# Layer-1 differential attention: both score maps of a head from one full-height matmul over zero-padded keys, with the key buffers moved and shared

A Trainium2 kernel in raw Bass, reviewed for correctness before it was run.

## The reference

~~~python
import math
import jax, jax.numpy as jnp
from jax import lax
import numpy as np
D_MODEL = 2048
BATCH = 1
SEQ = 256
DEPTH = 2
HEAD_DIM = 64
EPS = 1e-6
NEG = -1e30
A_WIDTH = D_MODEL // 2
A_BLOCKS = 16
A_BLOCK = A_WIDTH // A_BLOCKS
CONV_WIDTH = 4
RG_C = 8.0
B_HEADS = (D_MODEL // 2) // HEAD_DIM
B_WIDTH = B_HEADS * HEAD_DIM
DILATION_PAIRS = ((128, 1), (512, 4), (2048, 16))
EVEN_IN = 2 * A_WIDTH + 3 * B_WIDTH
EVEN_MIX = A_WIDTH + B_WIDTH
C_HEADS = D_MODEL // (2 * HEAD_DIM)
C_QK = HEAD_DIM
C_V = 2 * HEAD_DIM
ODD_IN = C_HEADS * (4 * C_QK + C_V)
ODD_MIX = C_HEADS * C_V
Q_BLOCK = 128
ROPE_THETA = 500000.0
ROT_DIM = HEAD_DIM // 4
D_FF = -(-8 * D_MODEL // (3 * 256)) * 256
N_EVEN = (DEPTH + 1) // 2
N_ODD = DEPTH // 2
kernel_name = "hybrid_rglru_dilated_diffattn_encoder"
def rms_norm(x, g):
    xf = x.astype(jnp.float32)
    y = xf * lax.rsqrt(jnp.mean(xf * xf, axis=-1, keepdims=True) + EPS)
    return (y * g.astype(jnp.float32)).astype(x.dtype)
def rope_tables(seq):
    pos = jnp.arange(seq, dtype=jnp.float32)
    inv = ROPE_THETA ** (-jnp.arange(0, ROT_DIM, 2, dtype=jnp.float32) / ROT_DIM)
    ang = pos[:, None] * inv[None, :]
    return jnp.cos(ang), jnp.sin(ang)
def apply_partial_rope(x, cos, sin):
    half = ROT_DIM // 2
    shp = (1, x.shape[1]) + (1,) * (x.ndim - 3) + (half,)
    c = cos.reshape(shp)
    s = sin.reshape(shp)
    x1 = x[..., :half].astype(jnp.float32)
    x2 = x[..., half:ROT_DIM].astype(jnp.float32)
    return jnp.concatenate([x1 * c - x2 * s, x2 * c + x1 * s,
                            x[..., ROT_DIM:].astype(jnp.float32)], axis=-1)
def _lin_combine(left, right):
    a_l, b_l = left
    a_r, b_r = right
    return a_l * a_r, a_r * b_l + b_r
def linear_scan(a, u, reverse):
    _, h = lax.associative_scan(_lin_combine, (a, u), reverse=reverse, axis=1)
    return h
def bidirectional_rglru(xc, w_r, b_r, w_i, b_i, lam):
    bsz, seq, _ = xc.shape
    xf = xc.astype(jnp.float32)
    xb = xf.reshape(bsz, seq, A_BLOCKS, A_BLOCK)
    r = jax.nn.sigmoid(jnp.einsum('bsne,dnef->dbsnf', xb, w_r.astype(jnp.float32)).reshape(2, bsz, seq, A_WIDTH)
                       + b_r.astype(jnp.float32)[:, None, None, :])
    i = jax.nn.sigmoid(jnp.einsum('bsne,dnef->dbsnf', xb, w_i.astype(jnp.float32)).reshape(2, bsz, seq, A_WIDTH)
                       + b_i.astype(jnp.float32)[:, None, None, :])
    log_a = -RG_C * r * jax.nn.softplus(-lam.astype(jnp.float32))[:, None, None, :]
    a = jnp.exp(log_a)
    u = jnp.sqrt(jnp.maximum(-jnp.expm1(2.0 * log_a), 0.0)) * (i * xf[None])
    h_fwd = linear_scan(a[0], u[0], reverse=False)
    h_bwd = linear_scan(a[1], u[1], reverse=True)
    return h_fwd + h_bwd
def dilated_branch(q, k, v, window, dilation):
    bsz, seq, nh, dh = q.shape
    half = window // (2 * dilation)
    blk = half
    L = seq // dilation
    nb = -(-L // blk)
    pad = nb * blk - L
    def by_residue(t):
        return t.reshape(bsz, L, dilation, nh, dh).transpose(0, 2, 1, 3, 4)
    def neighbours(t):
        tp = jnp.pad(t, ((0, 0), (0, 0), (blk, pad + blk), (0, 0), (0, 0)))
        tp = tp.reshape(bsz, dilation, nb + 2, blk, nh, dh)
        return jnp.concatenate([tp[:, :, :-2], tp[:, :, 1:-1], tp[:, :, 2:]], axis=3)
    qb = jnp.pad(by_residue(q), ((0, 0), (0, 0), (0, pad), (0, 0), (0, 0)))
    qb = qb.reshape(bsz, dilation, nb, blk, nh, dh)
    kb = neighbours(by_residue(k))
    vb = neighbours(by_residue(v))
    s = jnp.einsum('bdnqhe,bdnkhe->bdnhqk', qb, kb)
    rel = jnp.arange(3 * blk)[None, :] - blk - jnp.arange(blk)[:, None]
    band = jnp.abs(rel) <= half
    key_u = jnp.arange(nb)[:, None] * blk - blk + jnp.arange(3 * blk)[None, :]
    inrange = (key_u >= 0) & (key_u < L)
    valid = band[None, :, :] & inrange[:, None, :]
    s = jnp.where(valid[None, None, :, None, :, :], s, NEG)
    m = jnp.max(s, axis=-1, keepdims=True)
    p = jnp.exp(s - m)
    den = jnp.sum(p, axis=-1, keepdims=True)
    o = jnp.einsum('bdnhqk,bdnkhe->bdnqhe', p, vb) / den.transpose(0, 1, 2, 4, 3, 5)
    lse = (m + jnp.log(den))[..., 0].transpose(0, 1, 2, 4, 3)
    def back(t):
        t = t.reshape((bsz, dilation, nb * blk) + t.shape[4:])[:, :, :L]
        t = jnp.swapaxes(t, 1, 2)
        return t.reshape((bsz, seq) + t.shape[3:])
    return back(o), back(lse)
def dilated_mixture_attention(q, k, v):
    outs, lses = [], []
    for window, dilation in DILATION_PAIRS:
        o, l = dilated_branch(q, k, v, window, dilation)
        outs.append(o)
        lses.append(l)
    wts = jax.nn.softmax(jnp.stack(lses, axis=0), axis=0)
    return jnp.sum(wts[..., None] * jnp.stack(outs, axis=0), axis=0)
def even_mixer(h, w_in, conv_w, conv_b, w_r, b_r, w_i, b_i, lam, w_out, cos, sin):
    bsz, seq, _ = h.shape
    z = h @ w_in
    o1, o2, o3, o4 = A_WIDTH, 2 * A_WIDTH, 2 * A_WIDTH + B_WIDTH, 2 * A_WIDTH + 2 * B_WIDTH
    gate, xr, q, k, v = z[..., :o1], z[..., o1:o2], z[..., o2:o3], z[..., o3:o4], z[..., o4:]
    xc = lax.conv_general_dilated(
        xr, conv_w[:, None, :], window_strides=(1,),
        padding=[(CONV_WIDTH // 2, CONV_WIDTH - 1 - CONV_WIDTH // 2)],
        dimension_numbers=('NWC', 'WIO', 'NWC'), feature_group_count=A_WIDTH) + conv_b
    y_a = bidirectional_rglru(xc, w_r, b_r, w_i, b_i, lam) * jax.nn.gelu(gate.astype(jnp.float32))
    q = apply_partial_rope(q.reshape(bsz, seq, B_HEADS, HEAD_DIM), cos, sin) * (HEAD_DIM ** -0.5)
    k = apply_partial_rope(k.reshape(bsz, seq, B_HEADS, HEAD_DIM), cos, sin)
    v = v.reshape(bsz, seq, B_HEADS, HEAD_DIM).astype(jnp.float32)
    y_b = dilated_mixture_attention(q, k, v).reshape(bsz, seq, B_WIDTH)
    y = jnp.concatenate([y_a, y_b], axis=-1).astype(w_out.dtype)
    return y @ w_out
def diff_attention_mixer(h, w_in, lq1, lk1, lq2, lk2, subln, w_out, lam_init, cos, sin):
    bsz, seq, _ = h.shape
    z = h @ w_in
    qk_w = C_HEADS * 2 * C_QK
    q = z[..., :qk_w].reshape(bsz, seq, C_HEADS, 2, C_QK)
    k = z[..., qk_w:2 * qk_w].reshape(bsz, seq, C_HEADS, 2, C_QK)
    v = z[..., 2 * qk_w:].reshape(bsz, seq, C_HEADS, C_V).astype(jnp.float32)
    q = apply_partial_rope(q, cos, sin) * (C_QK ** -0.5)
    k = apply_partial_rope(k, cos, sin)
    f32 = jnp.float32
    lam = (jnp.exp(jnp.sum(lq1.astype(f32) * lk1.astype(f32)))
           - jnp.exp(jnp.sum(lq2.astype(f32) * lk2.astype(f32))) + lam_init)
    nq = seq // Q_BLOCK
    qb = jnp.swapaxes(q.reshape(bsz, nq, Q_BLOCK, C_HEADS, 2, C_QK), 0, 1)
    def block(qblk):
        s = jnp.einsum('bqhje,bkhje->bhjqk', qblk, k)
        p = jax.nn.softmax(s, axis=-1)
        att = p[:, :, 0] - lam * p[:, :, 1]
        return jnp.einsum('bhqk,bkhe->bqhe', att, v)
    o = jnp.swapaxes(lax.map(block, qb), 0, 1).reshape(bsz, seq, C_HEADS, C_V)
    o = rms_norm(o, subln) * (1.0 - lam_init)
    return o.reshape(bsz, seq, ODD_MIX).astype(w_out.dtype) @ w_out
def swiglu(h, w_gate, w_up, w_down):
    return (jax.nn.silu(h @ w_gate) * (h @ w_up)) @ w_down
def setup_inputs(seed: int = 0) -> dict:
    key = jax.random.key(seed)
    ks = iter(jax.random.split(key, 40))
    def nrm(shape, scale):
        return jax.random.normal(next(ks), shape, jnp.float32) * scale
    def gain(shape):
        return 1.0 + nrm(shape, 0.02)
    x = nrm((BATCH, SEQ, D_MODEL), 1.0)
    norm_mix_pre = gain((DEPTH, D_MODEL))
    norm_mix_post = gain((DEPTH, D_MODEL))
    norm_ffn_pre = gain((DEPTH, D_MODEL))
    norm_ffn_post = gain((DEPTH, D_MODEL))
    ev_w_in = nrm((N_EVEN, D_MODEL, EVEN_IN), D_MODEL ** -0.5)
    ev_conv_w = nrm((N_EVEN, CONV_WIDTH, A_WIDTH), CONV_WIDTH ** -0.5)
    ev_conv_b = nrm((N_EVEN, A_WIDTH), 0.02)
    ev_w_r = nrm((N_EVEN, 2, A_BLOCKS, A_BLOCK, A_BLOCK), A_BLOCK ** -0.5)
    ev_b_r = nrm((N_EVEN, 2, A_WIDTH), 0.02)
    ev_w_i = nrm((N_EVEN, 2, A_BLOCKS, A_BLOCK, A_BLOCK), A_BLOCK ** -0.5)
    ev_b_i = nrm((N_EVEN, 2, A_WIDTH), 0.02)
    a_c = jax.random.uniform(next(ks), (N_EVEN, 2, A_WIDTH), jnp.float32, 0.9, 0.999)
    base = a_c ** (1.0 / RG_C)
    ev_lam = jnp.log(base) - jnp.log1p(-base)
    ev_w_out = nrm((N_EVEN, EVEN_MIX, D_MODEL), EVEN_MIX ** -0.5)
    od_w_in = nrm((N_ODD, D_MODEL, ODD_IN), D_MODEL ** -0.5)
    od_lam_q1 = nrm((N_ODD, C_QK), 0.1)
    od_lam_k1 = nrm((N_ODD, C_QK), 0.1)
    od_lam_q2 = nrm((N_ODD, C_QK), 0.1)
    od_lam_k2 = nrm((N_ODD, C_QK), 0.1)
    od_subln = gain((N_ODD, C_V))
    od_w_out = nrm((N_ODD, ODD_MIX, D_MODEL), ODD_MIX ** -0.5)
    ffn_w_gate = nrm((DEPTH, D_MODEL, D_FF), D_MODEL ** -0.5)
    ffn_w_up = nrm((DEPTH, D_MODEL, D_FF), D_MODEL ** -0.5)
    ffn_w_down = nrm((DEPTH, D_FF, D_MODEL), D_FF ** -0.5)
    return {"x": x, "norm_mix_pre": norm_mix_pre, "norm_mix_post": norm_mix_post,
            "norm_ffn_pre": norm_ffn_pre, "norm_ffn_post": norm_ffn_post,
            "ev_w_in": ev_w_in, "ev_conv_w": ev_conv_w, "ev_conv_b": ev_conv_b,
            "ev_w_r": ev_w_r, "ev_b_r": ev_b_r, "ev_w_i": ev_w_i, "ev_b_i": ev_b_i,
            "ev_lam": ev_lam, "ev_w_out": ev_w_out,
            "od_w_in": od_w_in, "od_lam_q1": od_lam_q1, "od_lam_k1": od_lam_k1,
            "od_lam_q2": od_lam_q2, "od_lam_k2": od_lam_k2, "od_subln": od_subln,
            "od_w_out": od_w_out,
            "ffn_w_gate": ffn_w_gate, "ffn_w_up": ffn_w_up, "ffn_w_down": ffn_w_down}
def reference(x, norm_mix_pre, norm_mix_post, norm_ffn_pre, norm_ffn_post,
              ev_w_in, ev_conv_w, ev_conv_b, ev_w_r, ev_b_r, ev_w_i, ev_b_i, ev_lam, ev_w_out,
              od_w_in, od_lam_q1, od_lam_k1, od_lam_q2, od_lam_k2, od_subln, od_w_out,
              ffn_w_gate, ffn_w_up, ffn_w_down):
    seq = x.shape[1]
    cos, sin = rope_tables(seq)
    for layer in range(DEPTH):
        h = rms_norm(x, norm_mix_pre[layer])
        j = layer // 2
        if layer % 2 == 0:
            m = even_mixer(h, ev_w_in[j], ev_conv_w[j], ev_conv_b[j], ev_w_r[j], ev_b_r[j],
                           ev_w_i[j], ev_b_i[j], ev_lam[j], ev_w_out[j], cos, sin)
        else:
            lam_init = 0.8 - 0.6 * math.exp(-0.3 * layer)
            m = diff_attention_mixer(h, od_w_in[j], od_lam_q1[j], od_lam_k1[j], od_lam_q2[j],
                                     od_lam_k2[j], od_subln[j], od_w_out[j], lam_init, cos, sin)
        x = x + rms_norm(m.astype(x.dtype), norm_mix_post[layer])
        h = rms_norm(x, norm_ffn_pre[layer])
        f = swiglu(h, ffn_w_gate[layer], ffn_w_up[layer], ffn_w_down[layer])
        x = x + rms_norm(f.astype(x.dtype), norm_ffn_post[layer])
    return x
_drawn_inputs = setup_inputs
def setup_inputs(seed=0):
    import zlib
    import numpy as np
    out = dict(_drawn_inputs(seed))
    spreads = {}
    factors = {'norm_ffn_post': 3.466,
     'ev_b_r': 8.0,
     'ev_b_i': 8.0,
     'od_lam_k2': 3.777,
     'od_subln': 40.896,
     'od_lam_k1': 3.431}
    for name, (base, spread) in spreads.items():
        noise = np.random.default_rng([zlib.crc32(name.encode()), seed]).standard_normal(out[name].shape)
        drawn = base * np.exp(spread * noise) if base else spread * noise
        out[name] = __import__('jax').numpy.asarray(drawn.astype(out[name].dtype))
    for name, factor in factors.items():
        out[name] = (out[name] * factor).astype(out[name].dtype)
    return out
~~~

## The kernel before

This version passed the check below.

Parts that the change does not touch are left out, as marked.

~~~python
import math
from contextlib import ExitStack
import numpy as np
import concourse.bass as bass
from concourse import mybir
F32 = mybir.dt.float32
F32R = mybir.dt.float32r
BF16 = mybir.dt.bfloat16
ALU = mybir.AluOpType
ACT = mybir.ActivationFunctionType
AX = mybir.AxisListType
P = 128
T = 256
NT = T // P
D = 2048
KC = 512
KT = KC // P
NC = D // KC
EPS = 1e-6
NEG = -1e30
HD = 64
SCALE = HD ** -0.5
ROT = HD // 4
AW = D // 2
AT = AW // P
CONV = 4
DFF = -(-8 * D // (3 * 256)) * 256
NF = DFF // KC
CV = 2 * HD
LAM_INIT = 0.8 - 0.6 * math.exp(-0.3)
SCRATCH = 1024
RAW, HI, LO = 3, 4, 3
HI_LEAD, LO_LEAD = 3, 2
PAR_SLOT = 6
XP = T + CONV - 1
PAR = 3 * 2 * AT + (CONV + 1) * AT
C_LAM, C_BR, C_BI, C_CW, C_CB = 0, 2 * AT, 4 * AT, 6 * AT, 6 * AT + CONV * AT
HEADS_OF_GROUP = 8
SERIES = 9
class Task:
    def __init__(self, kind, b=0, layer=None, slot=None, k=(0, KT), src=None, what=None, g=0, t=0, c=0, i=0,
                 n=0, u=0, s=0, head=0, head_free=0, v_group=0, evac=None):
        self.kind, self.b, self.layer = kind, b, layer
        self.slot, self.k = slot, k
        self.src, self.what = src, what
        self.g, self.t, self.c, self.i = g, t, c, i
        self.n, self.u, self.s = n, u, s
        self.head, self.head_free, self.v_group, self.evac = head, head_free, v_group, evac
        self.rope = 0
        self.e = self.m = self.stat = self.sq = self.update = self.gained = None
        self.prev_pt = self.tok_free = self.stage_free = None
class Slot:
    def __init__(self, u, kg, n, first, last, w, cb=0, region="h", layer=0):
        self.u, self.n, self.first, self.last, self.layer = u, n, first, last, layer
        self.w, self.kg, self.cb, self.lhs = w, kg, cb, (region, kg)
        self.recurrent = w == "ev_out" and kg < 2
        self.adds, self.starts = w in ("ev_out", "od_out", "down"), w != "down" and kg == 0
        self.pre, self.early, self.mid, self.post = [], [], [], []
        self.b = self.block_e = None
# ... lines 60 to 76 left out
def mixer_slots(plan, layer):
# ... lines 78 to 85 left out
    else:
        order = [(w, g, 4 * i + g) for g in range(4) for i, w in enumerate("qkv")]
        groups, w_in, w_out = 4, "od_in", "od_out"
    def put(slot, front=False, **what):
        task = Task(layer=layer, b=b, **what)
        slots[slot].post.insert(0, task) if front else slots[slot].post.append(task)
# ... lines 92 to 110 left out
    for s in range(len(slots)):
        for kind, lag in (("s0", 0), ("pt", 1), ("pv", 2), ("s", 0)):
            for g, start in enumerate(starts):
                i = s - start - lag
                if 0 <= i < HEADS_OF_GROUP:
                    task = put(s, kind=kind, g=g, i=i, n=plan.heads + HEADS_OF_GROUP * g + i, v_group=evacs["v", g].n)
                    if kind == "pt" and layer == 1:
                        slots[s].early.append(Task("difference", n=task.n))
    for g, start in enumerate(starts):
        kg = g + 2 if layer == 0 else g
        last_head = plan.heads + HEADS_OF_GROUP * (g + 1) - 1
        if layer == 1:
            put(start + HEADS_OF_GROUP + 1, kind="heads", g=g)
            slots[start + HEADS_OF_GROUP + 2].early.append(Task("heads_scale", g=g))
        for t in range(NT):
            s = n_in if kg == 2 else start + HEADS_OF_GROUP + 2
            task = Task("T", b, layer, src="tok", g=kg, t=t, head=last_head)
            slots[s].post.insert(t if kg == 2 else len(slots[s].post), task)
    plan.heads += HEADS_OF_GROUP * groups
    if layer == 0:
        slot_of = [(12, 17, 21, 25)[i // 2] + i % 2 for i in range(AT)]
        for i, s in enumerate(slot_of):
            put(s - 2, kind="rg_conv", i=i)
            put(s, kind="rg_gates", i=i)
            if i % 2 == 0:
                for j in range(2):
                    put(s + 2, kind="rg_root", i=i + j)
            put(s + 2, kind="rg_scan", i=i)
            if i + 2 < AT:
                put(s + RAW + 1, kind="gate_weights", i=i + 2)
        for i, s in enumerate(slot_of):
            put(s + 3, front=True, kind="rg_out", i=i)
        for c in range(1, NC):
            slots[c - 1].mid.append(Task("input", c=c))
        put(PAR_SLOT, kind="load_parameters")
        for i in range(2):
            put(PAR_SLOT + 2, kind="gate_weights", i=i)
        for i in range(4):
            put(PAR_SLOT + i, kind="par", i=i)
    put(len(slots) - 12, kind="gains")
    slots[-12].post[-1].b = b + 1
    return slots
def half(slot, t, *between):
    if not between:
        return [Task("half", slot=slot, t=t)]
    return [Task("half", slot=slot, t=t, k=(0, 1)), *between, Task("half", slot=slot, t=t, k=(1, KT))]
def hi(u):
    return Task("hi", u=u)
def lo(u):
    return Task("lo", u=u)
def add_output(slot, t):
    return [Task("add_output", slot=slot, t=t)] if slot.adds else []
def run(slots):
    tasks = []
    for s in slots:
# ... lines 166 to 307 left out
def trunk(nc, x, norm_mix_pre, norm_mix_post, norm_ffn_pre, norm_ffn_post,
# ... lines 309 to 316 left out
    with ExitStack() as ctx:
        def sb(name, shape, dt=F32):
            return ctx.enter_context(nc.sbuf_tensor(name, shape, dt))
        def sem(name):
            return ctx.enter_context(nc.semaphore(name))
        raw = [sb(f"raw{i}", [P, KT, KC]) for i in range(RAW)]
        w_hi = [sb(f"w_hi{i}", [P, KT, KC], F32R) for i in range(HI)]
        w_lo = [sb(f"w_lo{i}", [P, KT, KC], F32R) for i in range(LO)]
        xs = sb("xs", [P, NT, D])
        yacc = sb("yacc", [P, NT, D])
        h_hi = sb("h_hi", [P, D // P, T], F32R)
        h_lo = sb("h_lo", [P, D // P, T], F32R)
        y_hi = sb("y_hi", [P, 2 * KT, T], F32R)
        y_lo = sb("y_lo", [P, 2 * KT, T], F32R)
        tok = sb("tok", [P, NT, KC])
        stage = sb("stage", [P, NT, KC])
        gx = sb("gx", [P, max(AT * XP, D)])
        gq = sb("gq", [P, D])
        qT = [sb(f"qT{i}", [P, KT, T]) for i in range(2)]
        kT = [sb(f"kT{i}", [P, KT, T]) for i in range(2)]
        vb = [sb(f"vb{i}", [P, NT, KC]) for i in range(2)]
        prob = sb("prob", [P, 2, T])
        probT = sb("probT", [P, 2, T])
        packed = probT[:, 0, 0:P]
        logc = sb("logc", [P, NT, T])
        ropes = sb("ropes", [P, NT, 4 * (ROT // 2)])
        ident = sb("ident", [P, P])
        sub_gain = sb("sub_gain", [P, CV])
        junk = sb("junk", [P, KC], BF16)
        par = sb("par", [P, PAR])
        rot = sb("rot", [P, 2, KC // HD, ROT])
        lqk = rot[:, :, :, :].rearrange("p a b c -> p (a b c)")
        hc = sb("hc", [P, 2, 2 * AT])
        poly = sb("poly", [P, 4, 2 * AT])
        small = sb("small", [P, 72])
        pre_gain, post_gain = gx[:, 0:D], gq[:, :]
        xrT = gx[:, 0:AT * XP].rearrange("p (i t) -> p i t", i=AT)
        rg_w = [gq[:, 512 * i:512 * (i + 1)].rearrange("p (g f) -> p g f", g=4) for i in range(2)]
        rg_x = [gq[:, 1024 + T * i:1024 + T * (i + 1)] for i in range(2)]
        rg_h = gq[:, 1536:2048].rearrange("p (d t) -> p d t", d=2)
        flat = yacc[:, :, :].rearrange("p t d -> p (t d)")
        halves = [flat[:, 2048 + 512 * i:2560 + 512 * i] for i in range(4)]
        for buf in (qT[1], kT[1]):
            flat_buf = buf[:, :, :].rearrange("p k t -> p (k t)")
            halves += [flat_buf[:, 0:512], flat_buf[:, 512:1024]]
        halves = [part.rearrange("p (d t) -> p d t", d=2) for part in halves]
        rg_r, rg_i, rg_a, rg_t = [[halves[i], halves[4 + i]] for i in range(4)]
        geluT = flat[:, 0:AT * T].rearrange("p (i t) -> p i t", i=AT)
        ss_y, ss_x = small[:, 0:8].rearrange("p (t c) -> p t c", t=2), small[:, 8:16].rearrange("p (t c) -> p t c", t=2)
        var_y, var_x, rstd_y, rstd_x = small[:, 16:18], small[:, 18:20], small[:, 20:22], small[:, 22:24]
        mx, nmx = small[:, 24:26], small[:, 26:28]
        den = [small[:, 28 + 2 * i:30 + 2 * i] for i in range(2)]
        rden = small[:, 32:34]
        nlam, lam_e, lam_s = small[:, 34:35], small[:, 36:38], small[:, 38:40]
        sub_ss, sub_var, sub_r = small[:, 40:48], small[:, 48:56], small[:, 56:64]
        minus_half = small[:, 64:72]
        acc = [[ctx.enter_context(nc.psum_tensor(f"acc{i}{t}", [P, KC], F32)) for t in range(NT)] for i in range(2)]
        tp = [ctx.enter_context(nc.psum_tensor(f"tp{i}", [P, KT, P], F32)) for i in range(2)]
        sc = ctx.enter_context(nc.psum_tensor("sc", [P, 2, T], F32))
        pv = ctx.enter_context(nc.psum_tensor("pv", [P, 2, T], F32))
# ... lines 377 to 385 left out
        tp_done = sem("tp_done")
        tp_free = [sem(f"tp_free{i}") for i in range(2)]
        t_hi = sem("t_hi")
        x_in = [sem(f"x_in{c}") for c in range(NC)]
# ... lines 390 to 399 left out
        upd_done = sem("upd_done")
        xg_done = sem("xg_done")
        rope_part = sem("rope_part")
        rope_done = sem("rope_done")
        s0_done = sem("s0_done")
        s_done = sem("s_done")
        max_part = sem("max_part")
        nmx_done = sem("nmx_done")
        s_free = sem("s_free")
        exp_done = sem("exp_done")
        att_part = sem("att_part")
        att_done = sem("att_done")
        pv_done = sem("pv_done")
        sub_sq = sem("sub_sq")
        sub_var_done = sem("sub_var_done")
        sub_rstd = sem("sub_rstd")
        heads_done = sem("heads_done")
        rden_done = sem("rden_done")
        o_done = sem("o_done")
        zero_done = sem("zero_done")
        par_T = sem("par_T")
        par_sb = sem("par_sb")
        prep_a = sem("prep_a")
        prep_v = sem("prep_v")
        conv_part = sem("conv_part")
        conv_done = sem("conv_done")
        gates_done = sem("gates_done")
        rg_act = sem("rg_act")
        rg_decay = sem("rg_decay")
        rg_root_done = sem("rg_root_done")
        rg_scan = sem("rg_scan")
        rg_out = sem("rg_out")
        rg_sum = sem("rg_sum")
        rg_hi = sem("rg_hi")
        RG_ACT, RG_DECAY, RG_SCAN, RG_OUT = 8, 2, 5, 2
        PREP = 25
        block = ctx.enter_context(nc.Block())
        def wait_event(eng, e):
            eng.wait_ge(tp_free[e % 2], e // 2 + 1)
        def wait_acc(eng, n, t):
            eng.wait_ge(acc_free[n % 2][t], n // 2 + 1)
        def wait_product(eng, u, t, off=0):
            eng.wait_ge(unit_done if t else half_done, u + 1 + off)
        def operand(lhs, hi, k, t):
            region, kg = lhs
            if region == "y" and kg < 2:
                src = y_hi if hi else y_lo
            else:
# ... lines 448 to 458 left out
        def _(sp):
            def load_first(src):
                for ks, landed_half in ((slice(0, KT // 2), first_landed), (slice(KT // 2, KT), landed[0])):
                    sp.dma_start(raw[0][:, ks, :], src.rearrange("(k p) n -> p k n", p=P)[:, ks, :]).then_inc(landed_half, 16)
            def load(u, src, it=0):
                if u >= RAW:
                    sp.wait_ge(lo_done, u - RAW + 1 + 12 * it)
                sp.dma_start(raw[u % RAW][:, :, :], src.rearrange("(k p) n -> p k n", p=P)).then_inc(landed[u % RAW], 16)
            def input_chunk(c):
                cols = slice(c * KC, (c + 1) * KC)
                sp.dma_start(xs[:, :, cols], x_rows[:, :, cols]).then_inc(x_in[c], 16)
                sp.dma_start(pre_gain[:, cols], norm_mix_pre[0, cols].partition_broadcast(P)).then_inc(x_in[c], 16)
            def load_parameters():
                for row, src in ((C_LAM, ev_lam[0].rearrange("d (i p) -> (d i) p", p=P)),
# ... lines 473 to 475 left out
                                 (C_CB, ev_conv_b[0].rearrange("(i p) -> i p", p=P))):
                    sp.dma_start(packed[row:row + src.shape[0], :], src).then_inc(par_in, 16)
                for i, src in enumerate((od_lam_q1, od_lam_k1, od_lam_q2, od_lam_k2)):
                    sp.dma_start(lqk[:, HD * i:HD * (i + 1)], src[0].partition_broadcast(P)).then_inc(par_in, 16)
                sp.dma_start(sub_gain[:, :], od_subln[0].partition_broadcast(P)).then_inc(par_in, 16)
                sp.dma_start(logc[:, :, :], log_count.rearrange("(t p) k -> p t k", p=P)).then_inc(par_in, 16)
                sp.dma_start(ropes[:, :, :], rope.rearrange("(t p) k -> p t k", p=P)).then_inc(par_in, 16)
            def recurrence_weights(i):
                for j, w in enumerate((ev_w_r, ev_w_i)):
                    for half in range(2):
                        p0 = HD * half
                        sp.dma_start(rg_w[i % 2][p0:p0 + HD, 2 * j:2 * j + 2, p0:p0 + HD],
                                      w[0, :, 2 * i + half].rearrange("d e f -> e d f")).then_inc(rgw_in[i % 2], 16)
            def gains(b):
                if b == 1:
                    sp.wait_ge(rg_out, RG_OUT * AT)
                else:
                    sp.wait_ge(yg_done, 8 * (b - 1))
                    sp.wait_ge(xg_done, 8 * b)
                post = norm_mix_post[b // 2] if b % 2 else norm_ffn_post[b // 2 - 1]
                sp.dma_start(post_gain, post.partition_broadcast(P)).then_inc(gain_in[0], 16)
                if b < 4:
                    pre = norm_ffn_pre[b // 2] if b % 2 else norm_mix_pre[b // 2]
                    sp.dma_start(pre_gain, pre.partition_broadcast(P)).then_inc(gain_in[1], 16)
            def load_slot(slot):
                block = NF - 1 if slot.w == "down" else slot.kg
                rows = slice(block * KC, (block + 1) * KC)
                src = weights[slot.w][slot.layer][rows, slot.cb * KC:(slot.cb + 1) * KC]
                if slot.u:
                    load(slot.u, src)
                else:
                    input_chunk(0)
                    sp.dma_start(ident[:, :], identity).then_inc(ident_in, 16)
                    load_first(src)
            def task_of(task):
                if task.kind == "half" and task.t == 0 and task.k[0] == 0:
                    load_slot(task.slot)
                elif task.kind == "gains":
# ... lines 514 to 518 left out
                elif task.kind == "gate_weights":
                    if task.i < 2:
                        sp.wait_ge(zero_done, 3)
                    else:
                        sp.wait_ge(gates_done, task.i - 1)
                    recurrence_weights(task.i)
                elif task.kind == "store":
                    cols = slice(task.c * KC, (task.c + 2) * KC)
                    sp.wait_ge(upd_done, plan.update[4, task.c + 1, task.t] + 1)
                    sp.dma_start(out_rows[:, task.t, cols], xs[:, task.t, cols]).then_inc(stored, 16)
            for part in plan.parts:
                if part.tasks:
# ... lines 531 to 533 left out
                wg, wu, wd = (weights[w][part.layer] for w in ("gate", "up", "down"))
                def body(base, cols, rows, it=0):
                    for i in range(2 * NC):
                        load(base.u + i, (wg if i < NC else wu)[(i % NC) * KC:(i % NC + 1) * KC, cols], it)
# ... lines 538 to 540 left out
                with sp.Fori(0, NF - 2) as it:
                    body(part.loop, bass.ds(it * KC + 2 * KC, KC), bass.ds(it * KC + KC, KC), it)
            sp.wait_ge(stored, 16 * NC)
        @block.scalar
        def _(act):
            def first_half():
                act.wait_ge(first_landed, 16)
                act.activation(w_hi[0][:, 0:KT // 2, :], raw[0][:, 0:KT // 2, :], ACT.Copy).then_inc(first_hi, 1)
            def rest_of_first():
                act.wait_ge(landed[0], 16)
                act.activation(w_hi[0][:, KT // 2:KT, :], raw[0][:, KT // 2:KT, :], ACT.Copy).then_inc(hi_done, 1)
            def hi(u, it=0):
                act.wait_ge(landed[u % RAW], 16 * (u // RAW + 1) + 16 * (12 // RAW) * it)
                if u >= HI:
                    act.wait_ge(unit_done, u - HI + 1 + 12 * it)
                act.activation(w_hi[u % HI][:, :, :], raw[u % RAW][:, :, :], ACT.Copy).then_inc(hi_done, 1)
            def square(task):
                if task.sq:
# ... lines 559 to 571 left out
            def operand_hi(task):
                act.wait_ge(tp_done, task.e + 1)
                act.activation(region_of(task)[0], tp[task.e % 2][:, :, :], ACT.Copy).then_inc(t_hi, 1)
            def evac(task):
                slot, n = task.n % 2, task.n
                for t in range(NT):
# ... lines 578 to 584 left out
                    else:
                        if task.stage_free[t] is not None:
                            act.wait_ge(tp_done, task.stage_free[t] + 1)
                        dst = stage[:, t, :]
                    func = ACT.Gelu_apprx_tanh if task.what == "gate" else ACT.Copy
                    act.activation(dst, acc[slot][t][:, :], func, scale=rstd_x[:, t:t + 1]).then_inc(acc_free[slot][t], 1)
            def transposed(task):
                if task.src in ("x", "tok"):
                    operand_hi(task)
                    return
                act.wait_ge(tp_done, task.e + 1)
                t0 = task.t * P
                if task.src == "gate":
                    dst = geluT[:, KT * task.g:KT * (task.g + 1), t0:t0 + P]
                elif task.src == "xr":
                    if task.g == 0 and task.t == 0:
                        act.wait_ge(xg_done, 8)
                    dst = xrT[:, KT * task.g:KT * (task.g + 1), CONV // 2 + t0:CONV // 2 + t0 + P]
                else:
                    if task.evac.head_free:
                        act.wait_ge(o_done, task.evac.head_free)
                    if task.layer == 0 and task.g == 1:
                        act.wait_ge(rg_out, RG_OUT * AT)
                    dst = (qT if task.src == "q" else kT)[task.g % 2][:, :, t0:t0 + P]
                act.activation(dst, tp[task.e % 2][:, :, :], ACT.Copy).then_inc(tp_free[task.e % 2], 1)
            def softmax(task):
                n = task.n
                act.wait_ge(nmx_done, n + 1)
                if n >= 2:
                    act.wait_ge(o_done, n - 1)
                if task.layer == 0:
                    for t in range(NT):
                        ins = act.activation(prob[:, t, :], prob[:, t, :], ACT.Exp, scale=SCALE, bias=nmx[:, t:t + 1],
                                             accum_out=den[n % 2][:, t:t + 1])
                    ins.then_inc(exp_done, 1)
                else:
                    act.wait_ge(tp_done, task.prev_pt + 1)
                    for m in range(2):
                        ins = act.activation(prob[:, m, :], sc[:, m, :], ACT.Exp, scale=SCALE, bias=nmx[:, m:m + 1],
                                             accum_out=den[n % 2][:, m:m + 1])
                    ins.then_inc(exp_done, 1)
            def prob_transposed(task):
                n = task.n
                act.wait_ge(tp_done, task.e + 1)
                if n:
                    act.wait_ge(pv_done, n)
                flat_tp = tp[task.e % 2][:, :, :].rearrange("p a b -> p (a b)")
                flat_pt = probT[:, :, :].rearrange("p a b -> p (a b)")
                cols = 2 * T if task.layer == 0 else T
                act.activation(flat_pt[:, 0:cols], flat_tp[:, 0:cols], ACT.Copy).then_inc(tp_free[task.e % 2], 1)
            def values(task):
                if task.layer == 1:
                    hd, t = task.i // 2, task.i % 2
                    act.wait_ge(o_done, task.n + 1)
                    if task.n > 16:
                        act.wait_ge(sub_sq, task.n - 16)
                    if task.i == 0 and task.g:
                        act.wait_ge(sub_var_done, task.g)
                    act.activation(probT[:, 1, 0:CV], tok[:, t, hd * CV:(hd + 1) * CV], ACT.Square,
                                   accum_out=sub_ss[:, task.i:task.i + 1]).then_inc(sub_sq, 1)
            def parameters(i):
                if i == 0:
                    act.wait_ge(par_T, 1)
                    act.activation(par[:, :], sc[:, :, :].rearrange("p a b -> p (a b)")[:, 0:PAR], ACT.Copy).then_inc(par_sb, 1)
                elif i == 1:
                    act.wait_ge(prep_v, 1)
# ... lines 651 to 653 left out
            def gates(i):
# ... lines 655 to 660 left out
                for d in range(2):
                    col = AT * d + i
                    act.activation(r[:, d, :], sc[:, d, :], ACT.Tanh, scale=0.5, bias=par[:, C_BR + col:C_BR + col + 1]).then_inc(rg_act, 1)
                    act.activation(gate_i[:, d, :], pv[:, d, :], ACT.Tanh, scale=0.5, bias=par[:, C_BI + col:C_BI + col + 1]).then_inc(rg_act, 1)
                act.wait_ge(rg_act, RG_ACT * i + 4)
# ... lines 666 to 673 left out
            def recurrence_hi(i):
                act.wait_ge(rg_out, RG_OUT * i + 1)
                act.activation(y_hi[:, i, :], rg_r[i % 2][:, 1, :], ACT.Copy).then_inc(rg_hi, 1)
            def task_of(task):
                if task.kind == "T":
# ... lines 679 to 709 left out
            def block_hi(base, it=0):
                for t in range(NT):
                    act.wait_ge(tp_done, base.e + t + 1 + NT * it)
                    act.activation(y_hi[:, 0:KT, t * P:(t + 1) * P], tp[t][:, :, :], ACT.Copy).then_inc(t_hi, 1)
            def body(base, it=0):
                block_hi(base, it)
# ... lines 716 to 729 left out
        def _(pe):
# ... lines 731 to 750 left out
            def transposes(e, pieces, off=0):
                if e >= 2:
                    pe.wait_ge(tp_free[e % 2], e // 2 + off)
                for dst, src in pieces:
                    ins = pe.transpose(dst, src, ident[:, :])
                ins.then_inc(tp_done, 1)
            def quarter(e, src, t):
                return [(tp[e % 2][:, k, :], src[:, t, k * P:(k + 1) * P]) for k in range(KT)]
            def task_of(task):
# ... lines 760 to 766 left out
                elif task.kind == "T":
                    if task.src == "x":
                        pe.wait_ge(xg_done, task.gained + 1)
                        src = x_buffer(task.g)
                    elif task.src == "tok":
# ... lines 772 to 782 left out
                    transposes(task.e, quarter(task.e, src, task.t))
                elif task.kind == "par" and task.i == 0:
                    pe.wait_ge(par_in, 16 * 12)
                    pe.transpose(sc[:, :, :].rearrange("p a b -> p (a b)")[:, 0:PAR], packed[0:PAR, :], ident[0:PAR, 0:PAR]).then_inc(par_T, 1)
                elif task.kind == "rg_gates":
                    i = task.i
                    pe.wait_ge(conv_done, i + 1)
                    pe.wait_ge(rgw_in[i % 2], 64 * (i // 2 + 1))
                    if i == 0:
                        pe.wait_ge(par_sb, 1)
                    else:
                        pe.wait_ge(rg_act, RG_ACT * (i - 1) + 4)
                    for j, bank in enumerate((sc, pv)):
                        for d in range(2):
                            mm = pe.matmul(bank[:, d, :], rg_w[i % 2][:, 2 * j + d, :], rg_x[i % 2], start=True, stop=True)
                    mm.then_inc(gates_done, 1)
                elif task.kind in ("s0", "s"):
                    n, j = task.n, int(task.kind == "s")
                    if j:
                        pe.wait_ge(s0_done, n + 1)
                    elif n > 16:
                        pe.wait_ge(exp_done, n)
                    elif n:
                        pe.wait_ge(s_free, n)
                    else:
                        pe.wait_ge(rg_act, RG_ACT * (AT - 1) + 4)
                    if task.i == 0:
                        for src in "qk":
                            for t in range(NT):
                                wait_event(pe, plan.ready[src, task.layer, task.g, t])
                    q, k = qT[task.g % 2], kT[task.g % 2]
                    if task.layer == 0:
                        r, kt, t = HD * (task.i % 2), task.i // 2, j
                    else:
                        r, kt, t = HD * j, task.i // 2, task.i % 2
                    pe.matmul(sc[:, j, :], q[r:r + HD, kt, t * P:(t + 1) * P], k[r:r + HD, kt, :],
                              start=True, stop=True).then_inc(s_done if j else s0_done, 1)
                elif task.kind == "pt":
                    if task.layer == 0:
                        pe.wait_ge(exp_done, task.n + 1)
                        flat_tp = tp[task.e % 2][:, :, :].rearrange("p a b -> p (a b)")
                        transposes(task.e, [(flat_tp[:, j * T + t * P:j * T + (t + 1) * P], prob[:, t, j * P:(j + 1) * P])
                                            for j in range(2) for t in range(NT)])
                    else:
                        pe.wait_ge(att_done, task.n - 16 + 1)
                        transposes(task.e, [(tp[task.e % 2][:, j, :], prob[:, 0, j * P:(j + 1) * P]) for j in range(2)])
                elif task.kind == "pv":
                    n = task.n
                    wait_event(pe, plan.pt[n])
                    if n:
# ... lines 833 to 837 left out
                    if task.layer == 0:
                        for t in range(NT):
                            for j in range(2):
                                mm = pe.matmul(pv[:, 0, t * HD:(t + 1) * HD], probT[:, j, t * P:(t + 1) * P],
                                               v[:, j, task.i * HD:(task.i + 1) * HD], start=j == 0, stop=j == 1)
                    else:
                        flat_pt, hd = probT[:, 0, :], task.i // 2
# ... lines 845 to 849 left out
            for part in plan.parts:
# ... lines 851 to 858 left out
                def down(u, n, base, it=0):
                    for t in range(NT):
                        pe.wait_ge(tp_free[t], base.e // 2 + 1 + it)
                    for cb in range(NC):
                        unit(u + cb, n + cb, ("y", 0), True, True, it)
# ... lines 864 to 873 left out
        def _(dve):
# ... lines 875 to 883 left out
            def operand_lo(e, m, hi_ap, lo_ap, it=0):
                dve.wait_ge(t_hi, m + 1 + NT * it)
                dve.tensor_tensor(lo_ap, tp[e % 2][:, :, :], hi_ap.bitcast(F32), ALU.subtract).then_inc(tp_free[e % 2], 1)
            def mean(task):
                if task.kind == "rms_x":
# ... lines 889 to 914 left out
            def softmax(task):
                n = task.n
                dve.wait_ge(s_done, n + 1)
                if n:
                    dve.wait_ge(exp_done, n)
                if task.layer == 0:
                    if n:
                        dve.wait_ge(tp_done, task.prev_pt + 1)
                    for t in range(NT):
                        ins = dve.tensor_tensor_reduce(prob[:, t, :], sc[:, t, :], logc[:, t, :], 1.0, 3.0 * NEG,
                                                       ALU.add, ALU.max, mx[:, t:t + 1])
                    ins.then_inc(s_free, 1)
                    dve.wait_ge(s_free, n + 1)
                else:
                    dve.tensor_reduce(mx, sc[:, :, :], AX.X, ALU.max).then_inc(max_part, 1)
                    dve.wait_ge(max_part, n - 16 + 1)
                dve.tensor_scalar(nmx, mx, -SCALE, None, ALU.mult).then_inc(nmx_done, 1)
# ... lines 932 to 942 left out
            def values(task):
# ... lines 944 to 948 left out
                if task.layer == 0:
# ... lines 950 to 953 left out
                    for t in range(NT):
                        ins = dve.tensor_scalar(tok[:, t, task.i * HD:(task.i + 1) * HD], pv[:, 0, t * HD:(t + 1) * HD],
                                                rden[:, t:t + 1], None, ALU.mult)
                    ins.then_inc(o_done, 1)
                else:
                    hd, t = task.i // 2, task.i % 2
                    dve.tensor_copy(tok[:, t, hd * CV:(hd + 1) * CV], pv[:, 0, 0:CV]).then_inc(o_done, 1)
            def heads_mean(g):
                dve.wait_ge(sub_sq, HEADS_OF_GROUP * (g + 1))
                if g:
                    dve.wait_ge(sub_rstd, g)
                dve.tensor_scalar(sub_var, sub_ss, 1.0 / CV, EPS, ALU.mult, ALU.add).then_inc(sub_var_done, 1)
            def heads_scale(g):
                dve.wait_ge(sub_rstd, g + 1)
                for i in range(HEADS_OF_GROUP):
                    o = tok[:, i % 2, i // 2 * CV:(i // 2 + 1) * CV]
                    ins = dve.scalar_tensor_tensor(o, o, sub_r[:, i:i + 1], sub_gain[:, :], ALU.mult, ALU.mult)
                ins.then_inc(heads_done, 1)
            def decay(i):
                r, a, t = [buf[i % 2] for buf in (rg_r, rg_a, rg_t)]
# ... lines 974 to 1040 left out
            v = [0]
            def prep(ins):
                ins.then_inc(prep_v, 1)
                v[0] += 1
                dve.wait_ge(prep_v, v[0])
# ... lines 1046 to 1106 left out
        def _(pool):
# ... lines 1108 to 1120 left out
            def gained(task):
# ... lines 1122 to 1131 left out
                cols = slice(task.c * KC, (task.c + 1) * KC)
                pool.tensor_tensor(x_buffer(task.c)[:, task.t, :], xs[:, task.t, cols], pre_gain[:, cols], ALU.mult).then_inc(xg_done, 1)
            def rotate(task):
                for t in range(NT):
# ... lines 1136 to 1145 left out
                    def per_head(a, b):
                        return table[:, :, a:b].broadcast_to([P, KC // HD, b - a])
                    pool.tensor_tensor(rot[:, 0], heads[:, :, 0:ROT], per_head(0, ROT), ALU.mult).then_inc(rope_part, 1)
                    pool.tensor_tensor(rot[:, 1, :, 0:h2], heads[:, :, h2:ROT], per_head(ROT, ROT + h2), ALU.mult).then_inc(rope_part, 1)
# ... lines 1150 to 1162 left out
                if i >= 2:
                    pool.wait_ge(rg_scan, RG_SCAN * (i - 2) + 2)
                tmp, x_i = prob[:, 1, :], rg_x[i % 2]
                def tap(j, dst):
                    col = C_CW + AT * j + i
                    args = (par[:, col:col + 1], par[:, C_CB + i:C_CB + i + 1], ALU.mult, ALU.add) if j == 0 else \
                        (par[:, col:col + 1], None, ALU.mult)
                    pool.tensor_scalar(dst, xrT[:, i, j:j + T], *args).then_inc(conv_part, 1)
                tap(0, x_i)
                for j in range(1, CONV):
                    tap(j, tmp)
                    pool.wait_ge(conv_part, k + 2 * j)
                    pool.tensor_tensor(x_i, x_i, tmp, ALU.add).then_inc(conv_done if j == CONV - 1 else conv_part, 1)
                    if j < CONV - 1:
                        pool.wait_ge(conv_part, k + 2 * j + 1)
            def task_of(task):
                if task.kind == "update":
                    gained(task)
                elif task.kind == "y_gain":
                    y_gain(task)
                elif task.kind in ("rms_x", "rms_y"):
                    rsqrt(task)
                elif task.kind == "evac" and task.what in ("q", "k"):
                    rotate(task)
                elif task.kind == "rg_conv":
                    convolve(task.i)
                elif task.kind == "heads":
                    pool.wait_ge(sub_var_done, task.g + 1)
                    pool.tensor_tensor(sub_r, sub_var, minus_half, ALU.pow).then_inc(sub_rstd, 1)
                if task.kind == "update" and task.b == 0 and task.c == NC - 1 and task.t == NT - 1:
                    for i in range(2):
                        pool.memset(rg_w[i], 0.0).then_inc(zero_done, 1)
                    pool.wait_ge(xg_done, 8)
                    pool.memset(xrT[:, :, 0:CONV // 2], 0.0).then_inc(zero_done, 1)
                    pool.memset(xrT[:, :, CONV // 2 + T:XP], 0.0).then_inc(zero_done, 1)
            for part in plan.parts:
                for task in part.tasks or ():
                    task_of(task)
def log_counts():
    pairs = ((128, 1), (512, 4), (2048, 16))
    t, k = np.meshgrid(np.arange(T), np.arange(T), indexing="ij")
    count = sum(((t - k) % d == 0) & (abs(t - k) <= w // 2) for w, d in pairs)
# ... lines 1205 to 1210 left out
_INS = ["x", "norm_mix_pre", "norm_mix_post", "norm_ffn_pre", "norm_ffn_post", "ev_w_in", "ev_conv_w", "ev_conv_b",
        "ev_w_r", "ev_b_r", "ev_w_i", "ev_b_i", "ev_lam", "ev_w_out", "od_w_in", "od_lam_q1", "od_lam_k1",
        "od_lam_q2", "od_lam_k2", "od_subln", "od_w_out", "ffn_w_gate", "ffn_w_up", "ffn_w_down"]
def kernel(**inputs):
# ... lines 1215 to 1221 left out
    args = [nc.dram_tensor(f"in_{n}", a.shape, mybir.dt.from_np(a.dtype), kind="ExternalInput").ap()
            for n, a in arrays.items()]
    args.append(nc.dram_tensor("out_0", arrays["x"].shape, F32, kind="ExternalOutput").ap())
# ... lines 1225 to 1228 left out
~~~

## The change

The two score maps of a differential-attention head were two K=64 matmuls into the two halves of the `sc` bank, with a semaphore wait between them. The change stores the transposed keys block-diagonally: map 0 on partitions 0–63, map 1 on partitions 64–127, and zeros elsewhere. One K=128, N=512 matmul then yields both maps. To add no SBUF, one padded buffer lies over the idle pre-gain area in `gx`, and the other is `kz`, which also serves as the two layer-0 `kT` buffers.

~~~diff
--- before.py
+++ after.py
@@ -31,8 +31,9 @@
 SCRATCH = 1024
 RAW, HI, LO = 3, 4, 3
 HI_LEAD, LO_LEAD = 3, 2
 PAR_SLOT = 6
+KEYS_SLOT = 4
 XP = T + CONV - 1
 PAR = 3 * 2 * AT + (CONV + 1) * AT
 C_LAM, C_BR, C_BI, C_CW, C_CB = 0, 2 * AT, 4 * AT, 6 * AT, 6 * AT + CONV * AT
 HEADS_OF_GROUP = 8
@@ -146,8 +147,10 @@
         for i in range(2):
             put(PAR_SLOT + 2, kind="gate_weights", i=i)
         for i in range(4):
             put(PAR_SLOT + i, kind="par", i=i)
+    if layer == 1:
+        put(KEYS_SLOT, kind="zero_keys")
     put(len(slots) - 12, kind="gains")
     slots[-12].post[-1].b = b + 1
     return slots
 def half(slot, t, *between):
@@ -332,9 +335,9 @@
         stage = sb("stage", [P, NT, KC])
         gx = sb("gx", [P, max(AT * XP, D)])
         gq = sb("gq", [P, D])
         qT = [sb(f"qT{i}", [P, KT, T]) for i in range(2)]
-        kT = [sb(f"kT{i}", [P, KT, T]) for i in range(2)]
+        kz = sb("kz", [P, KT, 2, T])
         vb = [sb(f"vb{i}", [P, NT, KC]) for i in range(2)]
         prob = sb("prob", [P, 2, T])
         probT = sb("probT", [P, 2, T])
         packed = probT[:, 0, 0:P]
@@ -348,17 +351,19 @@
         lqk = rot[:, :, :, :].rearrange("p a b c -> p (a b c)")
         hc = sb("hc", [P, 2, 2 * AT])
         poly = sb("poly", [P, 4, 2 * AT])
         small = sb("small", [P, 72])
+        kz_flat = kz[:, :, :, :].rearrange("p k m t -> p (k m t)")
+        kT = [kz_flat[:, KT * T * i:KT * T * (i + 1)].rearrange("p (k t) -> p k t", k=KT) for i in range(2)]
         pre_gain, post_gain = gx[:, 0:D], gq[:, :]
+        keys = [gx[:, 0:D].rearrange("p (k m t) -> p k m t", k=KT, m=2), kz]
         xrT = gx[:, 0:AT * XP].rearrange("p (i t) -> p i t", i=AT)
         rg_w = [gq[:, 512 * i:512 * (i + 1)].rearrange("p (g f) -> p g f", g=4) for i in range(2)]
         rg_x = [gq[:, 1024 + T * i:1024 + T * (i + 1)] for i in range(2)]
         rg_h = gq[:, 1536:2048].rearrange("p (d t) -> p d t", d=2)
         flat = yacc[:, :, :].rearrange("p t d -> p (t d)")
         halves = [flat[:, 2048 + 512 * i:2560 + 512 * i] for i in range(4)]
-        for buf in (qT[1], kT[1]):
-            flat_buf = buf[:, :, :].rearrange("p k t -> p (k t)")
+        for flat_buf in (qT[1][:, :, :].rearrange("p k t -> p (k t)"), kz_flat[:, KT * T:2 * KT * T]):
             halves += [flat_buf[:, 0:512], flat_buf[:, 512:1024]]
         halves = [part.rearrange("p (d t) -> p d t", d=2) for part in halves]
         rg_r, rg_i, rg_a, rg_t = [[halves[i], halves[4 + i]] for i in range(4)]
         geluT = flat[:, 0:AT * T].rearrange("p (i t) -> p i t", i=AT)
@@ -416,8 +421,9 @@
         heads_done = sem("heads_done")
         rden_done = sem("rden_done")
         o_done = sem("o_done")
         zero_done = sem("zero_done")
+        keys_zero = sem("keys_zero")
         par_T = sem("par_T")
         par_sb = sem("par_sb")
         prep_a = sem("prep_a")
         prep_v = sem("prep_v")
@@ -491,8 +497,10 @@
                     sp.wait_ge(rg_out, RG_OUT * AT)
                 else:
                     sp.wait_ge(yg_done, 8 * (b - 1))
                     sp.wait_ge(xg_done, 8 * b)
+                if b == 3:
+                    sp.wait_ge(s_done, 16 + 3 * HEADS_OF_GROUP)
                 post = norm_mix_post[b // 2] if b % 2 else norm_ffn_post[b // 2 - 1]
                 sp.dma_start(post_gain, post.partition_broadcast(P)).then_inc(gain_in[0], 16)
                 if b < 4:
                     pre = norm_ffn_pre[b // 2] if b % 2 else norm_mix_pre[b // 2]
@@ -604,10 +612,20 @@
                     if task.evac.head_free:
                         act.wait_ge(o_done, task.evac.head_free)
                     if task.layer == 0 and task.g == 1:
                         act.wait_ge(rg_out, RG_OUT * AT)
+                    if task.layer == 1 and task.src == "k":
+                        keys_transposed(task)
+                        return
                     dst = (qT if task.src == "q" else kT)[task.g % 2][:, :, t0:t0 + P]
                 act.activation(dst, tp[task.e % 2][:, :, :], ACT.Copy).then_inc(tp_free[task.e % 2], 1)
+            def keys_transposed(task):
+                t0, src = task.t * P, tp[task.e % 2]
+                act.wait_ge(keys_zero, 2)
+                for m in range(2):
+                    rows = slice(HD * m, HD * (m + 1))
+                    ins = act.activation(keys[task.g % 2][rows, :, m, t0:t0 + P], src[rows, :, :], ACT.Copy)
+                ins.then_inc(tp_free[task.e % 2], 1)
             def softmax(task):
                 n = task.n
                 act.wait_ge(nmx_done, n + 1)
                 if n >= 2:
@@ -797,8 +815,10 @@
                             mm = pe.matmul(bank[:, d, :], rg_w[i % 2][:, 2 * j + d, :], rg_x[i % 2], start=True, stop=True)
                     mm.then_inc(gates_done, 1)
                 elif task.kind in ("s0", "s"):
                     n, j = task.n, int(task.kind == "s")
+                    if j and task.layer == 1:
+                        return
                     if j:
                         pe.wait_ge(s0_done, n + 1)
                     elif n > 16:
                         pe.wait_ge(exp_done, n)
@@ -810,12 +830,15 @@
                         for src in "qk":
                             for t in range(NT):
                                 wait_event(pe, plan.ready[src, task.layer, task.g, t])
                     q, k = qT[task.g % 2], kT[task.g % 2]
-                    if task.layer == 0:
-                        r, kt, t = HD * (task.i % 2), task.i // 2, j
-                    else:
-                        r, kt, t = HD * j, task.i // 2, task.i % 2
+                    if task.layer == 1:
+                        kt, t = task.i // 2, task.i % 2
+                        pe.matmul(sc[:, :, :].rearrange("p m t -> p (m t)"), q[:, kt, t * P:(t + 1) * P],
+                                  keys[task.g % 2][:, kt, :, :].rearrange("p m t -> p (m t)"),
+                                  start=True, stop=True).then_inc(s_done, 1)
+                        return
+                    r, kt, t = HD * (task.i % 2), task.i // 2, j
                     pe.matmul(sc[:, j, :], q[r:r + HD, kt, t * P:(t + 1) * P], k[r:r + HD, kt, :],
                               start=True, stop=True).then_inc(s_done if j else s0_done, 1)
                 elif task.kind == "pt":
                     if task.layer == 0:
@@ -1174,8 +1197,13 @@
                     pool.wait_ge(conv_part, k + 2 * j)
                     pool.tensor_tensor(x_i, x_i, tmp, ALU.add).then_inc(conv_done if j == CONV - 1 else conv_part, 1)
                     if j < CONV - 1:
                         pool.wait_ge(conv_part, k + 2 * j + 1)
+            def zero_keys():
+                pool.wait_ge(xg_done, 8 * 3)
+                pool.wait_ge(s_done, 16)
+                for buf in keys:
+                    pool.memset(buf[:, :, :, :], 0.0).then_inc(keys_zero, 1)
             def task_of(task):
                 if task.kind == "update":
                     gained(task)
                 elif task.kind == "y_gain":
@@ -1185,8 +1213,10 @@
                 elif task.kind == "evac" and task.what in ("q", "k"):
                     rotate(task)
                 elif task.kind == "rg_conv":
                     convolve(task.i)
+                elif task.kind == "zero_keys":
+                    zero_keys()
                 elif task.kind == "heads":
                     pool.wait_ge(sub_var_done, task.g + 1)
                     pool.tensor_tensor(sub_r, sub_var, minus_half, ALU.pow).then_inc(sub_rstd, 1)
                 if task.kind == "update" and task.b == 0 and task.c == NC - 1 and task.t == NT - 1:
~~~

## The check

The check is the build for the chip, then a run in the instruction-level simulator with its race detector on. The run must end, and the outputs must be finite and agree with the reference within bounds. The ways it can end:

A. it passes
B. a data race: two accesses to the same memory (SBUF, PSUM or DRAM) that nothing orders, a PSUM bank conflict among them
C. a semaphore race: a wait that different increments can meet, or an increment or clear that is not ordered with a wait and can change what the wait sees
D. deadlock or hang: instructions wait on each other for ever, whether the build finds the cycle, the simulator stops, or the run times out
E. NaN or inf turns up in an output or on the way
F. wrong values: finite, but they differ from the reference by more than the check allows
G. a read of memory that was never written or still holds another tile's data, or an access out of bounds
H. the build refuses the kernel: no space, an operand or instruction that the hardware rules do not allow, or a check of the builder such as low-precision accumulation
I. the chip stops the program with an error

## The review, before the run

**Sizes and views.** `kz` is [128, 4, 2, 256], 2048 floats per partition, the same total as the two old `kT` buffers. The `kT` views take 1024 floats each. The last four `halves` land on the same ranges of `qT[1]` and the second `kT` as before. `gx` holds max(8·259, 2048) = 2072 floats, so `gx[:, 0:D]` fits. No SBUF is added.

**Arithmetic.** A 128-row block `kt` is one head, with map 0 in rows 0–63 and map 1 in rows 64–127. The old code read rows `HD * j`. The new one contracts all 128 rows against keys that are zero off the matching half, so `sc[:, m, :]` is still q_m·k_m. All rows of `q` are written, so no NaN meets a zero. ACT writes only `[rows, :, m, ...]`, so the zeros survive the second use of each buffer.

**Matmul form.** The output is 512 fp32 columns, exactly one PSUM bank, which the Trainium skill's PSUM page allows for one matmul. The moving operand `"p m t -> p (m t)"` is contiguous. With one full-height tile, the old `s0_done` wait between two row tiles is not needed in layer 1.

**The `sc` bank.** For n > 16 the writer waits `exp_done >= n`. That covers both exps of the previous head and, through `nmx_done`, the DVE max. For n = 16 it waits `s_free >= 16`, the last layer-0 read. Safe.

**Semaphore counts.** `s_done` still rises once per head: 16 in layer 0 and 32 in layer 1. `s0_done` now stops at 16, and its only visible waits are in layer 0. `keys_zero` gets two Pool increments and ACT waits for 2.

**Zeroing `gx`.** Pool waits `xg_done >= 24`, which is three updates of eight, so the pre-gain for b = 2 is no longer needed. The first projection uses x groups 0–3 in slots 0–3, so all b = 2 updates should precede slot 4's post list in Pool's order. Pool therefore does not wait on its own future work.

**Zeroing `kz`.** Pool waits `s_done >= 16`, after PE's last layer-0 key read. Recurrence use of the upper half ended before ACT's group-1 layer-0 writes, which wait on `rg_out`. That chain reaches `s_done`.

**Writes into the keys.** ACT waits `keys_zero`, then writes both partition halves from `tp`. Input and output start at the same partition, and dim 0 alone selects partitions. Only the second activation increments `tp_free`, the same in-order pattern used elsewhere. PE waits for the four q/k events at head 0 of a group, which carries Pool→ACT→PE order.

**Reuse.** Groups 0 and 2 use `gx`; groups 1 and 3 use `kz`. Rewriting for group g+2 still waits on `o_done` through `head_free`, which should cover the previous group's scores.

**Reloading `gx`.** `gains(3)` now waits `s_done >= 16 + 3 * HEADS_OF_GROUP` = 40, the last score of group 2. Group 3 does not touch `gx`. The following DMA is ordered after all PE reads and ACT writes there.

**Deadlock through SP.** Layer 1 has 48 input slots and 16 output slots. `gains` sits in slot 52, so SP has already issued the loads through slot 52 when it blocks. Group 2's values finish at slot 35, and its scores must end by about slot 48 for group 3 to feed the last output rows. PE can reach 40 without a load that SP is withholding.

**Order in the slot.** PE returns on `s` in layer 1, and `s_done` now fires at the `s0` position. DVE and ACT positions do not move, so they only see the signal earlier. ACT's first key transpose comes around slot 8, after Pool's zeroing in slot 4.

**Least trusted.** The overlay on `gx` deserves the least trust, with its orders spread over Pool, ACT, PE and SP. Left-out code could also hold another layer-1 `s0_done` wait or another use of `kT`. `x_buffer` is indexed as [P, NT, KC], which does not match `kT`, so that alias is unlikely.

Chances: A 88%, B 4%, C 1%, D 3%, E 0.5%, F 1.5%, G 0.5%, H 1%, I 0.5%.

Forecast: A

## The result

The version passed the check. It also gave the right result on a Trainium2 chip.

## An earlier try

An earlier version of this change failed with a data race:

~~~text
RaceCondition: Serialization hazard (Pool instruction with Q7 core 4 writing SBUF partitions 64-79 then Pool instruction with Q7 core 0 writing SBUF partitions 64-79): the earlier instruction is Pool instruction #153 and engine Pool is only synchronized with Pool instructions through #152 when the current instruction issues; two Q7 cores both reading, or both writing, the same 16 SBUF partitions at the same time can corrupt data and hang the Pool engine (seen on trn2 hardware). Make the Pool engine wait for the earlier instruction's completion before it issues the current one.
Earlier instruction:
I-11830 :  PL TensorTensor wait:S[rope_part]>=30 out=[dt.float32@stage_set+512:[[1024, 128], [64, 8], [1, 16]]] in=[dt.float32@rot_set:[[256, 128], [1, 128]], dt.float32@rot_set+128:[[256, 128], [1, 128]]] op=AluOpType.add  update:S[rope_done]++1
Current instruction:
I-11834 :  PL Memset out=[dt.float32@gx_set+132608:[[2072, 64], [512, 4], [1, 256]]] mode=Const constant=0  update:S[keys_zero]++1
~~~

From that version to this one:

~~~diff
--- before.py
+++ after.py
@@ -614,19 +614,19 @@
                     if task.layer == 0 and task.g == 1:
                         act.wait_ge(rg_out, RG_OUT * AT)
                     if task.layer == 1 and task.src == "k":
                         keys_transposed(task)
                         return
                     dst = (qT if task.src == "q" else kT)[task.g % 2][:, :, t0:t0 + P]
                 act.activation(dst, tp[task.e % 2][:, :, :], ACT.Copy).then_inc(tp_free[task.e % 2], 1)
             def keys_transposed(task):
                 t0, src = task.t * P, tp[task.e % 2]
-                act.wait_ge(keys_zero, 4)
+                act.wait_ge(keys_zero, 2)
                 for m in range(2):
                     rows = slice(HD * m, HD * (m + 1))
                     ins = act.activation(keys[task.g % 2][rows, :, m, t0:t0 + P], src[rows, :, :], ACT.Copy)
                 ins.then_inc(tp_free[task.e % 2], 1)
             def softmax(task):
                 n = task.n
                 act.wait_ge(nmx_done, n + 1)
                 if n >= 2:
                     act.wait_ge(o_done, n - 1)
@@ -1196,20 +1196,19 @@
                     tap(j, tmp)
                     pool.wait_ge(conv_part, k + 2 * j)
                     pool.tensor_tensor(x_i, x_i, tmp, ALU.add).then_inc(conv_done if j == CONV - 1 else conv_part, 1)
                     if j < CONV - 1:
                         pool.wait_ge(conv_part, k + 2 * j + 1)
             def zero_keys():
                 pool.wait_ge(xg_done, 8 * 3)
                 pool.wait_ge(s_done, 16)
                 for buf in keys:
-                    for m in range(2):
-                        pool.memset(buf[HD * m:HD * (m + 1), :, 1 - m, :], 0.0).then_inc(keys_zero, 1)
+                    pool.memset(buf[:, :, :, :], 0.0).then_inc(keys_zero, 1)
             def task_of(task):
                 if task.kind == "update":
                     gained(task)
                 elif task.kind == "y_gain":
                     y_gain(task)
                 elif task.kind in ("rms_x", "rms_y"):
                     rsqrt(task)
                 elif task.kind == "evac" and task.what in ("q", "k"):
                     rotate(task)
~~~

## Which parts matter

Each of these was run through the same check:

- the change without its part at lines 495 to 610 (from `post = norm_mix_post[b // 2] if b % 2 else norm_ffn_post[b // 2 - 1]`) of the kernel before: gave wrong values ("output 0 (1, 256, 2048): relative error 3.607e-01 (under 2e-2 is asked for); farthest at (0, 90, 1314): -10.28470230102539 for -0.5869524478912354")
- the change without its part at lines 801 to 817 (from `if j:`) of the kernel before: gave wrong values ("output 0 (1, 256, 2048): relative error 3.348e-01 (under 2e-2 is asked for); farthest at (0, 223, 1673): -8.370607376098633 for 0.8299703598022461")
- the change without its part at lines 1178 to 1189 (from `def task_of(task):`) of the kernel before: deadlocked ("DeadlockException: Deadlock detected! / simulate(): machine quiescent with 7 timeline(s) still parked — deadlock: /   core 0 I-10389: parked on SemWait { wait: SyncWait { sync_type: semaphore, id: 106, ant_name: Some("hi_done"), wait_mode: sem_ge_imm, wait_value: Some(202), wait_reg: None }, receive_overhead_ns: 11 }")

## Why

**Zeroing on Pool.** The earlier try decides this place. It cleared only the off-diagonal halves with `pool.memset(buf[HD * m:HD * (m + 1), :, 1 - m, :], 0.0)`. The race detector stopped at the memset whose pattern starts at `gx_set+132608`. Since 132608 = 64 × 2072, that is partition 64 of `gx`, the m = 1 piece.

The message says that Q7 core 0 served partitions 64-79 for that memset. The full-height TensorTensor before it had core 4 write those partitions. The two wrote different tensors, but Pool was synchronised with its own work only through #152, and the TensorTensor was #153.

The Trainium skill's GPSIMD page says that consecutive Pool instructions are no barrier between cores. `pool.wait_ge(xg_done, 8 * 3)` and `pool.wait_ge(s_done, 16)` do not cover that last rotation step.

The present `pool.memset(buf[:, :, :, :], 0.0)` covers all 128 partitions. Each core then stays on its own 16 partitions across the rotation and both memsets, and the version passed.

**Count and overlap.** Two memsets raise `keys_zero` twice, and ACT waits `keys_zero` for 2. Leaving the old 4 would never be met (not run). The memsets now also clear the diagonal blocks that ACT fills, so a late memset would erase keys.

Leaving out `zero_keys` and its dispatch deadlocked. In ACT's order the wait in `keys_transposed` comes first and the later `hi` conversions follow. With no Pool increment, ACT stops there. The one printed timeline waits for `hi_done` 202, which ACT raises, so it is most likely downstream. The other six timelines are not printed.

**Writer and reader must change together.** Dropping the PE parts left two K=64 matmuls reading `kT` views of `kz`, while ACT wrote the padded layout into `keys`. The relative error was 3.348e-01. Dropping lines 495 to 610 removed the `gains` wait and all of ACT's padded writing at once. Keys then went to `kT` while PE read `keys`, and the error was 3.607e-01.

**Old tenants.** `gx` holds the pre-gain until `xg_done` reaches 24, which is three updates of eight. `kz` holds layer-0 keys until `s_done` reaches 16. Each layer-0 head raises `s_done` only on its second matmul, after `s0_done`, so 16 covers all reads. The upper half of `kz` was recurrence scratch before that, and ACT's group-1 key writes wait for `rg_out`.

**Next tenant.** `gains(3)` waits `s_done` for 16 + 24 = 40, which is the last score of group 2 and the last reader of the `gx` keys. Group 3 uses `kz`.

**The score bank.** One matmul writes 512 fp32 columns, exactly the bank `sc`. For n > 16 it waits `exp_done` for n, which comes after both exps of the previous head. Those exps follow `nmx_done`, so the DVE maximum is covered too. Head 16 waits `s_free` for 16.

**Numbers.** All 128 rows of `q` are written, and the zeros sit opposite the other map's rows. ACT rewrites only the diagonal blocks, so the zeros serve both groups of a buffer.

**Not settled.** No run removes the `gains` wait alone or the `keys_zero` wait alone. Other orders may already cover either of them.

## On a chip

A simulator pass does not by itself show that the chip's timing meets only modelled hazards. The tool message says the Pool-core conflict was seen on trn2 hardware. Here the version also gave the right result on a Trainium2 chip, but how often it was run there is not shown.

## The review in hindsight

The forecast was right. The steps that decided it were the count of `keys_zero` (two increments, a wait for 2), the release of each aliased buffer ("Pool waits `xg_done >= 24`", `s_done >= 16`, then 40 for the reload), and the matching layouts of ACT's writes and PE's reads. The runs with a part left out agree that writer, reader and zeroing belong together.

One real gap remains. "Zeroing `gx`" asked only whether the old contents were dead and whether Pool waited on its own future work. It never asked whether Pool's memsets were safe against Pool's own preceding rotation. That was the hazard which broke the earlier try. It is absent here because the rotation and `buf[:, :, :, :]` both span all partitions, a property the review did not mention. The GPSIMD page's warning about consecutive Pool instructions could have prompted the check.

## What to carry to other kernels

When Pool work on a partition subrange is added beside full-height Pool work, check which Q7 core serves which partitions. Different tensors on the same 16 partitions can still conflict, so where the cores differ, check that Pool waits for the earlier one's completion. When a buffer is zeroed on one engine and filled on another, recount the increments whenever the number of memsets changes. Change a padded layout's writer and reader together, since a mismatch can give finite wrong values, as in both runs here.
